# A change to a kernel

A Trainium2 kernel in Tile for eight cores. Each change is traced through the code before it is run; then its result is given, and at the end why.

## The inputs

From the reference program:

~~~python
D_MODEL = 2048
BATCH = 1
SEQ = 256
DEPTH = 1
CHUNK = 64
Q_BLOCK = 128
FOX_HEADS = 8
FOX_HEAD_DIM = 128
FOX_WIDTH = FOX_HEADS * FOX_HEAD_DIM
HG_HEADS = 8
HG_KEY_DIM = 128
HG_VAL_DIM = 128
HG_KW = HG_HEADS * HG_KEY_DIM
HG_VW = HG_HEADS * HG_VAL_DIM
PEER_HEADS = 8
PEER_NKEYS = 128
PEER_EXPERTS = PEER_NKEYS * PEER_NKEYS
PEER_DKEY = 256
PEER_HALF = PEER_DKEY // 2
PEER_TOPK = 16
PEER_TOK_BLOCK = 128
EPS = 1e-6
SPLIT_SIZES = (FOX_WIDTH, FOX_WIDTH, FOX_WIDTH, FOX_HEADS,
               HG_KW, HG_KW, HG_VW, HG_VW,
               D_MODEL, D_MODEL)
N_IN = sum(SPLIT_SIZES)
kernel_name = "fox_hgrn2_peer_gated_hybrid"
_drawn_inputs = setup_float32
def setup_float32(seed: int = 0) -> dict:
    key = jax.random.key(0)
    ks = jax.random.split(key, 16)
    f32 = jnp.float32
    nrm = lambda k, shape, s: (jax.random.normal(k, shape, f32) * s)
    return {
        "x": nrm(ks[0], (BATCH, SEQ, D_MODEL), 1.0),
        "norm1_g": 1.0 + nrm(ks[1], (DEPTH, D_MODEL), 0.02),
        "w_in": nrm(ks[2], (DEPTH, D_MODEL, N_IN), D_MODEL ** -0.5),
        "fox_f_bias": 2.0 + nrm(ks[3], (DEPTH, FOX_HEADS), 0.1),
        "hg_lb_logits": nrm(ks[4], (DEPTH + 1, HG_KW), 0.1),
        "hg_norm_g": 1.0 + nrm(ks[5], (DEPTH, HG_VW), 0.02),
        "w_a_up": nrm(ks[6], (DEPTH, FOX_WIDTH, D_MODEL), FOX_WIDTH ** -0.5),
        "w_b_up": nrm(ks[7], (DEPTH, HG_VW, D_MODEL), HG_VW ** -0.5),
        "w_o": nrm(ks[8], (DEPTH, D_MODEL, D_MODEL), D_MODEL ** -0.5),
        "norm2_g": 1.0 + nrm(ks[9], (DEPTH, D_MODEL), 0.02),
        "peer_wq": nrm(ks[10], (DEPTH, D_MODEL, PEER_HEADS * PEER_DKEY), D_MODEL ** -0.5),
        "peer_keys": nrm(ks[11], (DEPTH, PEER_HEADS, 2, PEER_NKEYS, PEER_HALF), PEER_HALF ** -0.5),
        "peer_u": nrm(ks[12], (DEPTH, PEER_EXPERTS, D_MODEL), D_MODEL ** -0.5),
        "peer_v": nrm(ks[13], (DEPTH, PEER_EXPERTS, D_MODEL), (PEER_HEADS * PEER_TOPK) ** -0.5),
        "norm_f_g": 1.0 + nrm(ks[14], (D_MODEL,), 0.02),
    }
def setup_float32(seed=0):
    import zlib
    import numpy as np
    out = dict(_drawn_inputs(seed))
    spreads = {}
    factors = {'norm1_g': 4.518,
     'fox_f_bias': 3.882,
     'hg_lb_logits': 8.0,
     'hg_norm_g': 21.357,
     'norm2_g': 64.0,
     'norm_f_g': 7.763}
    for name, (base, spread) in spreads.items():
        noise = np.random.default_rng([zlib.crc32(name.encode()), seed]).standard_normal(out[name].shape)
        drawn = base * np.exp(spread * noise) if base else spread * noise
        out[name] = __import__('jax').numpy.asarray(drawn.astype(out[name].dtype))
    for name, factor in factors.items():
        out[name] = (out[name] * factor).astype(out[name].dtype)
    return out
def setup_inputs():
    return {k: jnp.asarray(v).astype(jnp.bfloat16) for k, v in setup_float32(0).items()}
~~~

## The kernel

This version passes the check below. Parts that the changes do not touch are left out, as marked.

~~~python
from contextlib import ExitStack
import numpy as np
import ml_dtypes
import concourse.bass as bass
import concourse.tile as tile
from concourse import mybir
BF = mybir.dt.bfloat16
F32 = mybir.dt.float32
U8 = mybir.dt.uint8
U32 = mybir.dt.uint32
ALU = mybir.AluOpType
AF = mybir.ActivationFunctionType
AX = mybir.AxisListType
RG = [list(range(8))]
EPS = 1e-6
NEG = -1.0e30
S4, S8 = 24, 7
ALL = ("core_a", "core_b", "hbm")
def input_shard_spec():
    return {
        "hg_lb_logits": (None, ALL),
        "hg_norm_g": (None, ALL),
# ... lines 23 to 32 left out
def _tables():
    idx = np.arange(128)
    ident = np.eye(128)
# ... lines 36 to 40 left out
    cb = np.concatenate([ident, np.tile(idx[None], (128, 1)), cm, tri, sel], axis=1).astype(ml_dtypes.bfloat16)
    s, t = idx[:, None], idx[None]
    ms = []
# ... lines 44 to 47 left out
    cu = np.concatenate([np.concatenate([m, m], axis=1) for m in ms], axis=1).astype(np.uint8)
    return cb, cu
def kernel(tc, ins, outs):
    E = mybir.EngineType
    with tc.manual_schedule(engines={E.PE, E.Activation, E.DVE, E.SP, E.Pool}):
        _body(tc, ins, outs)
def _body(tc, ins, outs):
# ... lines 55 to 59 left out
    V, S, G, T = nc.vector, nc.scalar, nc.gpsimd, nc.tensor
    class Exchange:
        def __init__(self, dests):
            self.cm = tc.collective(replica_groups=RG, shared_outs=[d for d in dests], sems=len(dests))
            self.cc = self.cm.__enter__()
            self.n = 0
        def send(self, o, i, kind, pat, sizes=None):
            sem = self.cc.sems[self.n]
            self.n += 1
            inc = self.cc.remote_dma_broadcast_einops(o, i, remote_sem=sem, sizes=sizes, **{kind: pat})
            return sem, inc, o
        def wait(self, h):
            self.cc.wait_inc(h[0], h[1], acquire=[h[2]])
        def close(self):
            self.cm.__exit__(None, None, None)
    with ExitStack() as top:
# ... lines 76 to 80 left out
        def slot(shape, dt=BF, tag="s4", bufs=S4):
            nbig[0] += 1
            return big.tile(shape, dt, name=f"{tag}_{nbig[0]}", tag=tag, bufs=bufs)
        def s8(shape, dt=BF):
            return slot(shape, dt, "s8", S8)
        nps = [0]
        def ps(shape, dt=F32, tag="ps", bufs=6):
            nps[0] += 1
            return psum.tile(shape, dt, name=f"ps{nps[0]}", tag=tag, bufs=bufs)
        epa = ExitStack()
        pa = epa.enter_context(tc.sbuf_pool(name="pa", bufs=1, side="right"))
        cb = const.tile([128, 576], BF, name="cb")
        cu = pa.tile([128, 5, 2, 128], U8, name="cu")
        ident, iota, cmask = (cb[:, i * 128 : i * 128 + 128] for i in range(3))
        sel = [cb[:, 512:544], cb[:, 544:576]]
        loads = []
        def ld(out, in_, win=0, after=None):
            h = nc.sync.dma_start(out=out, in_=in_)
            for name in ([loads[-win]] if win else []) + ([after.ins.name] if after is not None else []):
                tc.add_manual_dep(
                    h.ins, name,
                    mybir.DependencyInfo(mybir.DependencyClass.Sync, mybir.DependencyReason.DATA),
                    reason="bounds the loads in flight",
                )
            loads.append(h.ins.name)
        xn = s8([128, 2, 2048])
        x0 = ins["x"][0]
        ld(xn[:, 0, :], x0[0:128, :])
        S.dma_start(out=cb[:], in_=cb_d[:, :])
        g1n = pa.tile([16, 128], BF, name="g1n")
        S.dma_start(out=g1n[:], in_=ins["norm1_g"][0].rearrange("(k p) -> k p", p=128))
        ld(xn[:, 1, :], x0[128:256, :])
        lbl = pa.tile([128, 2], BF, name="lbl")
        S.dma_start(out=lbl[:], in_=ins["hg_lb_logits"][:, :].rearrange("l k -> k l"))
        fb = pa.tile([128, 1], BF, name="fb")
        S.dma_start(out=fb[:], in_=ins["fox_f_bias"][:, :].to_broadcast([128, 1]))
        w0 = ins["w_in"][0].rearrange("(k p) n -> p k n", p=128)
        W = {}
        def wload(name, off, stride, n):
            t = slot([128, 16, n]) if n == 128 else s8([128, 16, n])
            for h in range(1 if n < 256 else 2):
                ks = slice(0, 16) if n < 256 else slice(h * 8, h * 8 + 8)
                ld(t[:, ks, :], w0[:, ks, bass.ds(pid * stride + off, n)])
            W[name] = t
        wload("hf", 3080 + 1024, 128, 128)
        wload("hq", 3080, 128, 128)
        wfv = pa.tile([128, 16, 129], BF, name="w_fv")
        ld(wfv[:, :, 0:128], w0[:, :, bass.ds(pid * 128 + 2048, 128)])
        ld(wfv[:, :, 128:129], w0[:, :, bass.ds(pid + 3072, 1)])
        wload("fq", 0, 128, 128)
        wload("fk", 1024, 128, 128)
        ld(cu[:].rearrange("p a b c -> p (a b c)"), cu_d[:, :])
        wload("hi", 3080 + 2048, 128, 128)
        wload("ga", 7176, 256, 256)
        gbc = pa.tile([128, 128], BF, name="gbc")
        ld(gbc[:], ins["hg_norm_g"][:, :].to_broadcast([128, 128]))
        wload("hg", 3080 + 3072, 128, 128)
        wload("gb", 9224, 256, 256)
        wa = slot([128, 8, 256])
        ld(wa[:], ins["w_a_up"][0].rearrange("(k p) n -> p k n", p=128))
        wb = slot([128, 8, 256])
        ld(wb[:], ins["w_b_up"][0].rearrange("(k p) n -> p k n", p=128))
        u0 = ins["peer_u"][0]
        v0 = ins["peer_v"][0]
        UN = {}
        def uload(i, win=2, after=None):
            UN[i] = slot([128, 2048])
            ld(UN[i][:], u0[i * 128 : i * 128 + 128, :], win=win, after=after)
        UT = {}
        def uhalf(i, g, act):
            if g == 0:
                UT[i] = slot([128, 16, 128])
            tp = ps([128, 8, 128], BF, tag="tr", bufs=2)
            for k in range(8):
                kk = g * 8 + k
                T.transpose(tp[:, k, :], UN[i][:, kk * 128 : kk * 128 + 128], ident)
            if act:
                S.copy(UT[i][:, g * 8 : g * 8 + 8, :], tp[:])
            else:
                V.tensor_copy(UT[i][:, g * 8 : g * 8 + 8, :], tp[:])
        def utrans(i):
            uhalf(i, 0, False)
            uhalf(i, 1, True)
        xo = long.tile([128, 2, 256], BF, name="xo")
        ld(xo[:], x0.rearrange("(t p) d -> p t d", p=128)[:, :, bass.ds(pid * 256, 256)])
        g2 = long.tile([128, 2], BF, name="g2")
        ld(g2[:], ins["norm2_g"][0].rearrange("(k p) -> p k", p=128))
        kn = long.tile([128, 2, 128], BF, name="kn")
        ld(kn[:], ins["peer_keys"][0, 0].rearrange("c n d -> n c d"))
        oaA = slot([128, 8, 256])
        obA = slot([128, 8, 256])
        mgA = [slot([128, 8, 256]) for _ in range(2)]
        hiA = [slot([128, 8, 256]) for _ in range(2)]
        ssA = long.tile([8, 256], F32, name="ssA")
        x1A = long.tile([128, 8, 64], BF, name="x1A")
        X1 = Exchange([oaA[:], obA[:], mgA[0][:], mgA[1][:], hiA[0][:], hiA[1][:], ssA[:], x1A[:]])
        neghalf = const.tile([128, 2], F32, name="neghalf")
        G.memset(neghalf[:], -0.5)
        onesf = const.tile([128, 128], F32, name="onesf")
        G.memset(onesf[:], 1.0)
        ones = const.tile([128, 1], BF, name="ones")
        G.memset(ones[:], 1.0)
        one_t = pa.tile([128, 256], F32, name="one_t")
        G.memset(one_t[:], 1.0)
        AT = pa.tile([128, 3, 128], BF, name="AT")
        G.memset(AT[:], 0.0)
        identf = const.tile([128, 128], F32, name="identf")
        G.tensor_copy(identf[:], ident)
        trif = pa.tile([128, 128], F32, name="trif")
        G.tensor_copy(trif[:], cb[:, 384:512])
        ident2 = const.tile([128, 128], BF, name="ident2")
        lbd = pa.tile([128, 1], F32, name="lbd")
        V.tensor_tensor(lbd[:], lbl[:, 0:1], lbl[:, 1:2], ALU.subtract)
        lb = pa.tile([128, 1], F32, name="lb")
        S.activation(lb[:], lbd[:], AF.Sigmoid)
        oml = pa.tile([128, 1], F32, name="oml")
        V.tensor_scalar(oml[:], lb[:], -1.0, 1.0, ALU.mult, ALU.add)
        noml = pa.tile([128, 1], F32, name="noml")
        V.tensor_scalar(noml[:], lb[:], 1.0, None, ALU.subtract)
        fbf = pa.tile([128, 1], F32, name="fbf")
        V.tensor_copy(fbf[:], fb[:])
        junk = slot([128, 2048])
        ss1 = pa.tile([128, 2], F32, name="ss1")
        for tt in range(2):
            S.activation(junk[:], xn[:, tt, :], AF.Square, accum_out=ss1[:, tt : tt + 1])
        g1p = ps([128, 16], BF)
        T.transpose(g1p[:], g1n[:], ident[:16, :16])
        g1T = pa.tile([128, 16], F32, name="g1T")
        V.tensor_copy(g1T[:], g1p[:])
        hT = s8([128, 16, 256])
        ms1 = pa.tile([128, 2], F32, name="ms1")
        rstd = pa.tile([128, 2], F32, name="rstd")
        for tt in range(2):
# ... lines 214 to 226 left out
        def z_cols(w, c0=0):
            p = ps([128, 256])
            for k in range(16):
                T.matmul(p[:], lhsT=w[:, k, c0 : c0 + 128], rhs=hT[:, k, :], start=k == 0, stop=k == 15)
            return p
        def z_rows(w, n):
            p = ps([128, 2, n])
            for tt in range(2):
                for k in range(16):
                    T.matmul(
                        p[:, tt, :], lhsT=hT[:, k, tt * 128 : tt * 128 + 128], rhs=w[:, k, :n],
                        start=k == 0, stop=k == 15,
                    )
            return p
        phf = ps([128, 256])
        rstdh = pa.tile([128, 2], F32, name="rstdh")
        dg = pa.tile([128, 2, 128], F32, name="dg")
# ... lines 244 to 252 left out
        rbc = pa.tile([128, 256], F32, name="rbc")
        V.tensor_copy(rbc[:], rbp[:])
        zhf = pa.tile([128, 256], F32, name="zhf")
        V.tensor_tensor(zhf[:], phf[:], rbc[:], ALU.mult)
        sgf = pa.tile([128, 256], F32, name="sgf")
# ... lines 258 to 260 left out
        fg = pa.tile([128, 256], F32, name="fg")
        V.tensor_scalar(fg[:], sgf[:], oml[:], lb[:], ALU.mult, ALU.add)
        kin = pa.tile([128, 256], F32, name="kin")
        V.tensor_scalar(kin[:], sgf[:], noml[:], oml[:], ALU.mult, ALU.add)
        p = z_cols(W["hq"])
        zhq = pa.tile([128, 256], F32, name="zhq")
        V.tensor_tensor(zhq[:], p[:], rbc[:], ALU.mult)
        sgq = pa.tile([128, 256], F32, name="sgq")
        S.activation(sgq[:], zhq[:], AF.Sigmoid)
        S.preload_act_table_set("natural_log_exp_and_others")
        logf = pa.tile([128, 256], F32, name="logf")
        S.activation(logf[:], fg[:], AF.Ln)
        b = pa.tile([128, 256], F32, name="b")
        V.tensor_tensor_scan(b[:], one_t[:], logf[:], 0.0, ALU.mult, ALU.add)
        pfv = z_rows(wfv, 129)
        zf = pa.tile([128, 2], F32, name="zf")
        V.tensor_tensor(zf[:], pfv[:, :, 128], rstd[:], ALU.mult)
        V.tensor_scalar(zf[:], zf[:], fbf[:], None, ALU.add)
        az = pa.tile([128, 2], F32, name="az")
# ... lines 280 to 282 left out
        zneg = pa.tile([128, 2], F32, name="zneg")
        V.tensor_scalar(zneg[:], zf[:], -1.0, 0.0, ALU.mult, ALU.max)
        qin = pa.tile([128, 256], F32, name="qin")
        G.tensor_tensor(qin[:], zhq[:], sgq[:], ALU.mult)
        fv = pa.tile([128, 2, 128], BF, name="fv")
        for tt in range(2):
            S.activation(fv[:, tt, :], pfv[:, tt, 0:128], AF.Copy, scale=rstd[:, tt : tt + 1])
        nlf = pa.tile([128, 2], F32, name="nlf")
        nlb = pa.tile([128, 2, 128], F32, name="nlb")
        LV = (128, 64, 32, 16, 8)
        DE = s8([128, 7, 256], F32)
        EE = s8([128, 7, 256], F32)
        XX = slot([128, 7, 256])
        def blk(ap, h):
            return ap.rearrange("p (n s h) -> p n s h", s=2, h=h)
        b8 = b[:].rearrange("p (n h) -> p n h", h=8)
        mid8 = b8[:, :, 3:4].to_broadcast([128, 32, 8])
        for li, h in enumerate(LV):
# ... lines 301 to 306 left out
            if li == 0:
                V.tensor_tensor(nlf[:], zneg[:], az[:], ALU.add)
                for tt in range(2):
                    G.tensor_scalar(nlb[:, tt, :], onesf[:], nlf[:, tt : tt + 1], None, ALU.mult)
# ... lines 311 to 318 left out
        SP = ps([128, 384])
        T.matmul(SP[:, 0:128], lhsT=ident, rhs=cmask, start=True, stop=False)
        T.matmul(SP[:, 256:384], lhsT=ident, rhs=cmask, start=False, stop=False)
        for o in (0, 128):
            T.matmul(SP[:, o : o + 128], lhsT=nlb[:, 0, :], rhs=trif[:], start=False, stop=False)
        T.matmul(SP[:, 256:384], lhsT=nlb[:, 0, :], rhs=onesf[:], start=False, stop=False)
        T.matmul(SP[:, 256:384], lhsT=nlb[:, 1, :], rhs=trif[:], start=False, stop=False)
        qT = pa.tile([128, 256], BF, name="qT")
        V.tensor_tensor(qT[:], p[:], rbc[:], ALU.mult)
        for li, h in enumerate(LV):
            ee, xx = blk(EE[:, li, :], h), blk(XX[:, li, :], h)
            V.tensor_tensor(xx[:, :, 1, :], ee[:, :, 1, :], blk(qin[:], h)[:, :, 1, :], ALU.mult)
            V.tensor_tensor(xx[:, :, 0, :], ee[:, :, 0, :], blk(kin[:], h)[:, :, 0, :], ALU.mult)
        G.tensor_tensor(XX[:, 5, :], EE[:, 5, :], qin[:], ALU.mult)
        G.tensor_tensor(XX[:, 6, :], EE[:, 6, :], kin[:], ALU.mult)
        p = z_cols(W["fk"])
        kT = pa.tile([128, 256], BF, name="kT")
        V.scalar_tensor_tensor(kT[:], p[:], 128.0**-0.5, rbc[:], ALU.mult, ALU.mult)
        phi = z_rows(W["hi"], 128)
        T.matmul(SP[:, 0:128], lhsT=qT[:, 0:128], rhs=kT[:, 0:128], start=False, stop=False)
        T.matmul(SP[:, 128:384], lhsT=qT[:, 128:256], rhs=kT[:], start=False, stop=True)
        pl0 = ps([128, 128])
        T.matmul(pl0[:], lhsT=XX[:, 0, 0:128], rhs=XX[:, 0, 128:256], start=True, stop=True)
        S.copy(AT[:, 2, :], pl0[:])
        spv = [SP[:, 0:128], SP[:, 128:384]]
        pes, lss, nms = {}, {}, {}
        for tt in (1, 0):
            n = 128 * (tt + 1)
            nm = pa.tile([128, 1], F32, name=f"nm{tt}")
            V.tensor_reduce(nm[:], spv[tt], axis=AX.X, op=ALU.max, negate=True)
            pes[tt] = pa.tile([128, 256], F32, name=f"pe{tt}")
            lss[tt] = pa.tile([128, 1], F32, name=f"ls{tt}")
            S.activation(pes[tt][:, :n], spv[tt], AF.Exp, bias=nm[:], accum_out=lss[tt][:])
        def score(m):
            pl = ps([128, 2, 128])
            lk, lq = (m + 1, m + 1) if m < 4 else (6, 5)
            for tt in range(2):
                c = slice(tt * 128, tt * 128 + 128)
                T.matmul(pl[:, tt, :], lhsT=XX[:, lk, c], rhs=XX[:, lq, c], start=True, stop=True)
            V.copy_predicated(AT[:, 0:2, :], cu[:, m, :, :], pl[:])
        score(0)
        score(1)
        score(2)
        score(3)
        for tt in (1, 0):
            n = 128 * (tt + 1)
            rl = pa.tile([128, 1], F32, name=f"rl{tt}")
            V.reciprocal(rl[:], lss[tt][:])
            nms[tt] = pa.tile([128, 256], BF, name=f"pn{tt}")
            V.tensor_scalar(nms[tt][:, :n], pes[tt][:, :n], rl[:], None, ALU.mult)
        score(4)
        hv = pa.tile([128, 2, 128], BF, name="hv")
        for tt in range(2):
            V.tensor_scalar(hv[:, tt, :], phi[:, tt, :], rstd[:, tt : tt + 1], None, ALU.mult)
        th = {}
        def gate_z(nme, ct):
            if nme not in th:
                th[nme] = (
                    slot([128, 2, 256], F32, "s2", 4),
                    slot([128, 2, 256], F32, "s2", 4),
                )
            z, t = th[nme]
            p = z_cols(W[nme], ct * 128)
            V.tensor_tensor(z[:, ct, :], p[:], rbc[:], ALU.mult)
            S.activation(t[:, ct, :], z[:, ct, :], AF.Tanh, scale=0.5)
        gate_z("ga", 0)
        pT = pa.tile([128, 3, 128], BF, name="pT")
        ptp = ps([128, 3, 128], BF, tag="tr", bufs=2)
        for tt in (1, 0):
            for kt in range(tt + 1):
                T.transpose(ptp[:, tt + kt, :], nms[tt][:, kt * 128 : kt * 128 + 128], ident)
        V.tensor_copy(pT[:], ptp[:])
        oa_p = ps([128, 256])
        T.matmul(oa_p[:, :128], lhsT=fv[:, 0, :], rhs=pT[:, 0, :], start=True, stop=True)
        T.matmul(oa_p[:, 128:], lhsT=fv[:, 0, :], rhs=pT[:, 1, :], start=True, stop=False)
        T.matmul(oa_p[:, 128:], lhsT=fv[:, 1, :], rhs=pT[:, 2, :], start=False, stop=True)
        oa = pa.tile([128, 256], BF, name="oa")
        S.copy(oa[:], oa_p[:])
        h_oa = X1.send(oaA[:], oa[:], "repeat", "R p f -> S p R f")
        po = ps([128, 2, 128])
        T.matmul(po[:, 0, :], lhsT=AT[:, 0, :], rhs=hv[:, 0, :], start=True, stop=True)
        T.matmul(po[:, 1, :], lhsT=AT[:, 2, :], rhs=hv[:, 0, :], start=True, stop=False)
        T.matmul(po[:, 1, :], lhsT=AT[:, 1, :], rhs=hv[:, 1, :], start=False, stop=True)
        sso = pa.tile([128, 2], F32, name="sso")
        for tt in range(2):
            S.activation(junk[:, :128], po[:, tt, :], AF.Square, accum_out=sso[:, tt : tt + 1])
        V.tensor_scalar(sso[:], sso[:], 1.0 / 128, EPS, ALU.mult, ALU.add)
        ro = pa.tile([128, 2], F32, name="ro")
        G.tensor_tensor(ro[:], sso[:], neghalf[:], ALU.pow)
        gate_z("ga", 1)
        p = z_rows(W["hg"], 128)
        thg = pa.tile([128, 2, 128], F32, name="thg")
        zg = pa.tile([128, 2, 128], F32, name="zg")
        gs = pa.tile([128, 2, 128], F32, name="gs")
        for tt in range(2):
            S.activation(thg[:, tt, :], p[:, tt, :], AF.Tanh, scale=rstdh[:, tt : tt + 1])
            V.scalar_tensor_tensor(zg[:, tt, :], p[:, tt, :], rstdh[:, tt : tt + 1], gbc[:], ALU.mult, ALU.mult)
        V.scalar_tensor_tensor(gs[:], thg[:], 1.0, zg[:], ALU.add, ALU.mult)
        ob = pa.tile([128, 2, 128], BF, name="ob")
        obp = ps([128, 256], BF)
        for tt in range(2):
            V.scalar_tensor_tensor(ob[:, tt, :], po[:, tt, :], ro[:, tt : tt + 1], gs[:, tt, :], ALU.mult, ALU.mult)
        gate_z("gb", 0)
        for tt in range(2):
            T.transpose(obp[:, tt * 128 : tt * 128 + 128], ob[:, tt, :], ident)
        obT = pa.tile([128, 256], BF, name="obT")
        ob_done = V.tensor_copy(obT[:], obp[:])
        wo = s8([128, 16, 256])
        wov = ins["w_o"][0].rearrange("(k p) n -> p k n", p=128)
        for h in range(2):
            ld(wo[:, h * 8 : h * 8 + 8, :], wov[:, h * 8 : h * 8 + 8, :], after=ob_done if h == 0 else None)
        h_ob = X1.send(obA[:], obT[:], "repeat", "R p f -> S p R f")
        gate_z("gb", 1)
        X1.wait(h_oa)
        X1.wait(h_ob)
        def up(w, oA, ct):
            p = ps([128, 256])
            for r in range(8):
                T.matmul(
                    p[:], lhsT=w[:, r, ct * 128 : ct * 128 + 128], rhs=oA[:, r, :],
                    start=r == 0, stop=r == 7,
                )
            return p
        m1, h_mg = [], []
        for ct in range(2):
            m = pa.tile([128, 256], F32, name=f"m1{ct}")
            p = up(wa, oaA, ct)
            V.scalar_tensor_tensor(m[:], th["ga"][1][:, ct, :], 1.0, p[:], ALU.add, ALU.mult)
            m1.append(m)
        for ct in range(2):
            m = pa.tile([128, 256], F32, name=f"m2{ct}")
            p = up(wb, obA, ct)
            V.scalar_tensor_tensor(m[:], th["gb"][1][:, ct, :], 1.0, p[:], ALU.add, ALU.mult)
            mg = pa.tile([128, 256], BF, name=f"mg{ct}")
            mg_done = V.tensor_tensor(mg[:], m1[ct][:], m[:], ALU.add)
            h_mg.append(X1.send(mgA[ct][:], mg[:], "repeat", "R p f -> S p R f"))
        epa.close()
        for h in h_mg:
            X1.wait(h)
        g2h = long.tile([128, 2], F32, name="g2h")
        V.tensor_scalar(g2h[:], g2[:], 0.5, None, ALU.mult)
        wq = s8([128, 16, 256])
        wqv = ins["peer_wq"][0].rearrange("(k p) n -> p k n", p=128)
        for h in range(2):
            ld(wq[:, h * 8 : h * 8 + 8, :], wqv[:, h * 8 : h * 8 + 8, :], after=mg_done if h == 0 else None)
        pb = top.enter_context(tc.sbuf_pool(name="pb", bufs=1, side="right", reuse_waits="tile"))
        x1s = pb.tile([128, 8, 64], BF, name="x1s")
        sq = pb.tile([128, 2, 256], BF, name="sq")
        px, h_hi = [], []
        for dt in range(2):
            p = ps([128, 256])
            for tt in range(2):
                T.matmul(
                    p[:, tt * 128 : tt * 128 + 128], lhsT=xo[:, tt, dt * 128 : dt * 128 + 128], rhs=ident2[:],
                    start=tt == 0, stop=False,
                )
            px.append(p)
        def wo_part(dt, ct):
            for r in range(8):
                T.matmul(
                    px[dt][:], lhsT=wo[:, 2 * r + ct, dt * 128 : dt * 128 + 128], rhs=mgA[ct][:, r, :],
                    start=False, stop=ct == 1 and r == 7,
                )
        def x1_out(dt):
            hi = pb.tile([128, 256], BF, name=f"hi{dt}")
            hi_done = V.tensor_scalar(hi[:], px[dt][:], g2h[:, dt : dt + 1], None, ALU.mult)
            S.activation(sq[:, dt, :], px[dt][:], AF.Square, scale=0.5)
            h_hi.append(X1.send(hiA[dt][:], hi[:], "repeat", "R p f -> S p R f"))
            V.tensor_scalar(
                x1s[:].rearrange("p s (d t r) -> p d t s r", d=2, t=2)[:, dt],
                px[dt][:].rearrange("p (t s r) -> p t s r", t=2, s=8),
                0.5, None, ALU.mult,
            )
            return hi_done
# ... lines 493 to 498 left out
        for i in range(8):
            uload(i, after=hi_done if i == 0 else None)
        ssp = ps([1, 256])
        for dt in range(2):
            T.matmul(ssp[:], lhsT=ones[:], rhs=sq[:, dt, :], start=dt == 0, stop=dt == 1)
        ssr = pb.tile([1, 256], F32, name="ssr")
        S.copy(ssr[:], ssp[:])
        h_ss = X1.send(ssA[:], ssr[:], "repeat", "R p f -> S (R p) f")
        h_x1 = X1.send(x1A[:], x1s[:], "rearrange", "R p S f -> S p R f")
        for h in (*h_hi, h_ss, h_x1):
            X1.wait(h)
        X1.close()
        kTk = long.tile([128, 2, 128], BF, name="kTk")
        kp = ps([128, 2, 128], BF)
        for c in range(2):
            T.transpose(kp[:, c, :], kn[:, c, :], ident)
        V.tensor_copy(kTk[:], kp[:])
        qh = pb.tile([128, 2, 256], BF, name="qh")
        ql = pb.tile([128, 2, 256], BF, name="ql")
        pq = [ps([128, 256]) for _ in range(2)]
        for ct in range(2):
            for c in range(2):
                for r in range(8):
                    T.matmul(
                        pq[c][:], lhsT=wq[:, 2 * r + ct, c * 128 : c * 128 + 128], rhs=hiA[ct][:, r, :],
                        start=ct == 0 and r == 0, stop=ct == 1 and r == 7,
                    )
        for c in range(2):
            S.copy(qh[:, c, :], pq[c][:])
            V.tensor_tensor(ql[:, c, :], pq[c][:], qh[:, c, :], ALU.subtract)
        utrans(0)
        utrans(1)
        for i in range(8, 16):
            uload(i)
        gf = pb.tile([32, 2048], BF, name="gf")
        ld(gf[:], ins["norm_f_g"][None, :].to_broadcast([32, 2048]))
        Vt = {}
        def vload(i):
            Vt[i] = slot([128, 2048])
            ld(Vt[i][:], v0[i * 128 : i * 128 + 128, :], win=2)
        for i in range(3):
            vload(i)
        rt = pb.tile([128, 96], BF, name="rt")
        Gr = s8([128, 8, 512])
        FO = s8([128, 2, 2048])
        rcv = [pb.tile([128, 2, 512], BF, name=f"rcv{dc}") for dc in range(4)]
        rfA = pb.tile([128, 2, 1], F32, name="rfA")
        X2 = Exchange(
            [rt[:], Gr[:]]
            + [rcv[dc][:].rearrange("p a b -> p (a b)") for dc in range(4)]
            + [FO[:, :, dc * 512 : dc * 512 + 512] for dc in range(4)]
            + [rfA[:]]
        )
        r2tp = ps([128, 2])
        for tt in range(2):
            T.matmul(r2tp[:, tt : tt + 1], lhsT=ssA[:, tt * 128 : tt * 128 + 128], rhs=onesf[:8, 0:1], start=True, stop=True)
        r2t = pb.tile([128, 2], F32, name="r2t")
        V.tensor_scalar(r2t[:], r2tp[:], 1.0 / 2048, EPS, ALU.mult, ALU.add)
        G.tensor_tensor(r2t[:], r2t[:], neghalf[:], ALU.pow)
        sps = []
        for tt in range(2):
            tsl = slice(tt * 128, tt * 128 + 128)
            sp = ps([128, 2, 128])
            for c in range(2):
                T.matmul(sp[:, c, :], lhsT=qh[:, c, tsl], rhs=kTk[:, c, :], start=True, stop=False)
                T.matmul(sp[:, c, :], lhsT=ql[:, c, tsl], rhs=kTk[:, c, :], start=False, stop=True)
            sps.append(sp)
        d2 = pb.tile([128, 2, 128], F32, name="d2")
        r2p = ps([128, 256])
        r2b = pb.tile([128, 256], F32, name="r2b")
        rsrc = pb.tile([16, 8, 96], BF, name="rsrc")
        R = [dict() for _ in range(2)]
        def rt_tile(name, shape, dt=F32):
            for tt in range(2):
                R[tt][name] = pb.tile(shape, dt, name=f"{name}{tt}")
# ... lines 574 to 590 left out
        def route():
# ... lines 592 to 669 left out
            for tt in range(2):
                rp = ps([16, 3, 128], BF)
                for j in range(3):
                    T.transpose(rp[:, j, :], R[tt]["pk"][:, j, :], ident)
                V.tensor_copy(
                    rsrc[:].rearrange("p s (j t r) -> p t j s r", j=3, t=2)[:, tt],
                    rp[:].rearrange("p j (s r) -> p j s r", s=8),
                )
            X2.wait(X2.send(rt[:], rsrc[:], "rearrange", "R p S f -> S (R p) f"))
            yield
            rtf = pb.tile([128, 96], F32, name="rtf")
            V.tensor_copy(rtf[:], rt[:])
            OJ = s8([128, 32, 128])
            OI = s8([128, 32, 128])
            Gs = s8([128, 8, 512])
            gsv = Gs[:].rearrange("p s (i t) -> p t s i", t=32)
            for q in range(8):
                for j in range(4):
                    t = q * 4 + j
                    V.tensor_scalar(OJ[:, t, :], iota, rtf[:, 32 + t : 33 + t], None, ALU.is_equal)
                    (G if j == 3 else V).tensor_scalar(
                        OI[:, t, :], iota, rtf[:, t : t + 1], rtf[:, 64 + t : 65 + t], ALU.is_equal, ALU.mult
                    )
                if q % 2 == 1:
                    yield
                    for qq in (q - 1, q):
                        gp = ps([128, 4, 128])
                        for j in range(4):
                            t = qq * 4 + j
                            T.matmul(gp[:, j, :], lhsT=OJ[:, t, :], rhs=OI[:, t, :], start=True, stop=True)
                        S.copy(gsv[:, qq * 4 : qq * 4 + 4].rearrange("p t s i -> p t (s i)"), gp[:])
            X2.wait(X2.send(Gr[:], Gs[:], "rearrange", "R p S f -> S p R f"))
            yield
        steps = route()
        H = s8([128, 16, 256])
        hz = {}
        def hid(i, ks):
            i2, ii = divmod(i, 2)
            if i not in hz:
                hz[i] = hz[i - 1] if ii else ps([128, 2, 256])
            p = hz[i]
            for k in ks:
                T.matmul(
                    p[:, ii, :], lhsT=UT[i][:, k, :], rhs=hiA[k % 2][:, k // 2, :],
                    start=k == 0, stop=k == 15,
                )
        zs = {}
        def hid_scale(i2):
            zs[i2] = slot([128, 2, 256], F32, "s2", 4)
            V.tensor_tensor(zs[i2][:], hz[i2 * 2][:], r2b[:].unsqueeze(1).to_broadcast([128, 2, 256]), ALU.mult)
        def hid_act(i2):
            S.activation(H[:, i2 * 2 : i2 * 2 + 2, :], zs[i2][:], AF.Gelu_apprx_tanh)
        A = None
        grv = Gr[:].rearrange("p q (i t r) -> p t i q r", i=16, t=2)
        hv5 = H[:].rearrange("p i (t q r) -> p t i q r", t=2, q=8)
        def gate(i0, n, e=V):
            for tt in range(2):
                isl = slice(i0, i0 + n)
                e.tensor_tensor(av5[:, tt, isl], hv5[:, tt, isl], grv[:, tt, isl], ALU.mult)
        nsteps = [3, 2, 1, 1, 1, 0, 1, 0, 1, 1, 1, 1, 1, 0, 0, 0]
        for i in range(16):
            act = i < 11
            if i + 2 < 16:
                uhalf(i + 2, 0, act)
            hid(i, range(8))
            if i + 2 < 16:
                uhalf(i + 2, 1, True)
            hid(i, range(8, 16))
            if i + 3 < 16:
                vload(i + 3)
            for _ in range(nsteps[i]):
                next(steps, None)
            if i % 2 == 1:
                hid_scale(i // 2)
                if i == 3:
                    hid_act(0)
                if i >= 3:
                    hid_act(i // 2)
            if i == 14:
                A = s8([128, 16, 256])
                av5 = A[:].rearrange("p i (t q r) -> p t i q r", t=2, q=8)
                gate(0, 4)
                gate(4, 4, G)
                gate(8, 4)
        for _ in steps:
# ... lines 755 to 757 left out
        ssf = pb.tile([32, 8], F32, name="ssf")
        fj = pb.tile([32, 256], BF, name="fj")
        rf = pb.tile([32, 1], F32, name="rf")
        def vhalf(dc, tt, snd):
            p = ps([128, 512])
            for i in range(16):
                T.matmul(
                    p[:], lhsT=A[:, i, tt * 128 : tt * 128 + 128], rhs=Vt[i][:, dc * 512 : dc * 512 + 512],
                    start=i == 0, stop=i == 15,
                )
            if tt == 0:
                V.tensor_copy(snd[:, tt, :], p[:])
            else:
                V.tensor_copy(snd[:, tt, 0:256], p[:, 0:256])
                S.copy(snd[:, tt, 256:512], p[:, 256:512])
        def finish(dc):
            rc = rcv[dc]
            fin = slot([32, 512], BF, "fin", 2)
            pp = [ps([32, 256]) for _ in range(2)]
            for h in range(2):
                for kk in range(2):
                    d = dc * 4 + h * 2 + kk
                    T.matmul(
                        pp[h][:, kk * 128 : kk * 128 + 128], lhsT=x1A[:, d // 2, (d % 2) * 32 : (d % 2) * 32 + 32],
                        rhs=ident, start=kk == 0, stop=False,
                    )
            for h in range(2):
                c = slice(h * 256, h * 256 + 256)
                T.matmul(pp[h][:], lhsT=sel[0], rhs=rc[:, 0, c], start=False, stop=False)
                T.matmul(pp[h][:], lhsT=sel[1], rhs=rc[:, 1, c], start=False, stop=True)
            for h in range(2):
                S.activation(fj[:], pp[h][:], AF.Square, accum_out=ssf[:, dc * 2 + h : dc * 2 + h + 1])
            for h in (1, 0):
                c = slice(h * 256, h * 256 + 256)
                V.tensor_tensor(fin[:, c], pp[h][:], gf[:, dc * 512 + h * 256 : dc * 512 + h * 256 + 256], ALU.mult)
            done.append(
                X2.send(FO[:, :, dc * 512 : dc * 512 + 512], fin[:], "repeat", "R (t p) f -> S (R p) t f", {"t": 2})
            )
            if dc == 3:
                V.tensor_reduce(rf[:], ssf[:], axis=AX.X, op=ALU.add)
                V.tensor_scalar(rf[:], rf[:], 1.0 / 2048, EPS, ALU.mult, ALU.add)
                G.tensor_tensor(rf[:], rf[:], neghalf[:32, :1], ALU.pow)
                done.append(X2.send(rfA[:], rf[:], "repeat", "R (t p) f -> S (R p) t f", {"t": 2}))
        done = []
        for dc in range(4):
            snd = slot([128, 2, 512], BF, "s2", 4)
            vhalf(dc, 0, snd)
            if dc:
                finish(dc - 1)
            vhalf(dc, 1, snd)
            h = X2.send(
                rcv[dc][:].rearrange("p a b -> p (a b)"), snd[:].rearrange("p a b -> p (a b)"),
                "rearrange", "R (S p) f -> S (R p) f",
            )
# ... lines 812 to 817 left out
        OO = s8([128, 2, 2048])
        for tt in range(2):
            for h in range(2):
                c = slice(h * 1024, h * 1024 + 1024)
                if h == 0:
                    V.tensor_scalar(OO[:, tt, c], FO[:, tt, c], rfA[:, tt, :], None, ALU.mult)
# ... lines 824 to 828 left out
~~~

## The check

Each version is built for the chip and then run in the instruction-level simulator with its race detector on. The run must end, and the outputs must be finite and agree with the reference within bounds. A version can fail by a data race, a semaphore race, a deadlock, NaN or inf, wrong values, a read of memory that it has not written, or a refusal by the build. The simulator fills memory that was never written with NaN and refuses most reads of bytes that still belong to an earlier tile. Tile gives a tile its slot at its first write; tiles of one tag take their slots in the order in which the code first writes them, while other ready work may be reordered; a deadlock over slots is found when the kernel is built.

## Change 1, to the kernel above

~~~diff
--- before.py
+++ after.py
@@ -143,21 +143,36 @@
         u0 = ins["peer_u"][0]
         v0 = ins["peer_v"][0]
         UN = {}
-        def uload(i, win=2, after=None):
+        DT = (12, 13, 14, 15)
+        def uload(i, after=None):
             UN[i] = slot([128, 2048])
-            ld(UN[i][:], u0[i * 128 : i * 128 + 128, :], win=win, after=after)
+            u = u0[i * 128 : i * 128 + 128, :]
+            if i in DT:
+                uv = u.rearrange("(m j) (a f) -> a j m f", m=4, a=4)
+                for a in range(4):
+                    ld(UN[i][a * 32 : a * 32 + 32, :].rearrange("p (m f) -> p m f", m=4), uv[a], win=8)
+            else:
+                ld(UN[i][:], u, win=2, after=after)
         UT = {}
         def uhalf(i, g, act):
             if g == 0:
                 UT[i] = slot([128, 16, 128])
             tp = ps([128, 8, 128], BF, tag="tr", bufs=2)
+            un = UN[i][:].rearrange("p (r k i) -> p k r i", r=8, k=16)
             for k in range(8):
-                kk = g * 8 + k
-                T.transpose(tp[:, k, :], UN[i][:, kk * 128 : kk * 128 + 128], ident)
+                T.transpose(tp[:, k, :], un[:, g * 8 + k], ident)
             if act:
                 S.copy(UT[i][:, g * 8 : g * 8 + 8, :], tp[:])
             else:
                 V.tensor_copy(UT[i][:, g * 8 : g * 8 + 8, :], tp[:])
+        def ublocks(i, ms):
+            if i not in UT:
+                UT[i] = slot([128, 16, 128])
+            for m in ms:
+                V.transpose(
+                    UT[i][:].rearrange("p k (m j) -> p m k j", m=4)[:, m],
+                    UN[i][:, m * 512 : m * 512 + 512].rearrange("p (b k i) -> p k b i", b=2, k=16),
+                )
         def utrans(i):
             uhalf(i, 0, False)
             uhalf(i, 1, True)
@@ -337,9 +352,17 @@
         phi = z_rows(W["hi"], 128)
         T.matmul(SP[:, 0:128], lhsT=qT[:, 0:128], rhs=kT[:, 0:128], start=False, stop=False)
         T.matmul(SP[:, 128:384], lhsT=qT[:, 128:256], rhs=kT[:], start=False, stop=True)
-        pl0 = ps([128, 128])
-        T.matmul(pl0[:], lhsT=XX[:, 0, 0:128], rhs=XX[:, 0, 128:256], start=True, stop=True)
-        S.copy(AT[:, 2, :], pl0[:])
+        pl0 = ps([128, 3, 128])
+        T.matmul(pl0[:, 2, :], lhsT=XX[:, 0, 0:128], rhs=XX[:, 0, 128:256], start=True, stop=True)
+        pls = [ps([128, 2, 2, 128]) for _ in range(2)]
+        for m in range(5):
+            lk, lq = (m + 1, m + 1) if m < 4 else (6, 5)
+            for tt in range(2):
+                c = slice(tt * 128, tt * 128 + 128)
+                T.matmul(
+                    pl0[:, tt, :] if m == 4 else pls[m // 2][:, m % 2, tt, :],
+                    lhsT=XX[:, lk, c], rhs=XX[:, lq, c], start=True, stop=True,
+                )
         spv = [SP[:, 0:128], SP[:, 128:384]]
         pes, lss, nms = {}, {}, {}
         for tt in (1, 0):
@@ -350,23 +373,19 @@
             lss[tt] = pa.tile([128, 1], F32, name=f"ls{tt}")
             S.activation(pes[tt][:, :n], spv[tt], AF.Exp, bias=nm[:], accum_out=lss[tt][:])
         def score(m):
-            pl = ps([128, 2, 128])
-            lk, lq = (m + 1, m + 1) if m < 4 else (6, 5)
-            for tt in range(2):
-                c = slice(tt * 128, tt * 128 + 128)
-                T.matmul(pl[:, tt, :], lhsT=XX[:, lk, c], rhs=XX[:, lq, c], start=True, stop=True)
-            V.copy_predicated(AT[:, 0:2, :], cu[:, m, :, :], pl[:])
+            V.copy_predicated(AT[:, 0:2, :], cu[:, m, :, :], pl0[:, 0:2, :] if m == 4 else pls[m // 2][:, m % 2])
         score(0)
         score(1)
-        score(2)
-        score(3)
         for tt in (1, 0):
             n = 128 * (tt + 1)
             rl = pa.tile([128, 1], F32, name=f"rl{tt}")
             V.reciprocal(rl[:], lss[tt][:])
             nms[tt] = pa.tile([128, 256], BF, name=f"pn{tt}")
             V.tensor_scalar(nms[tt][:, :n], pes[tt][:, :n], rl[:], None, ALU.mult)
+        score(2)
+        score(3)
         score(4)
+        V.tensor_copy(AT[:, 2, :], pl0[:, 2, :])
         hv = pa.tile([128, 2, 128], BF, name="hv")
         for tt in range(2):
             V.tensor_scalar(hv[:, tt, :], phi[:, tt, :], rstd[:, tt : tt + 1], None, ALU.mult)
@@ -382,6 +401,7 @@
             V.tensor_tensor(z[:, ct, :], p[:], rbc[:], ALU.mult)
             S.activation(t[:, ct, :], z[:, ct, :], AF.Tanh, scale=0.5)
         gate_z("ga", 0)
+        gate_z("ga", 1)
         pT = pa.tile([128, 3, 128], BF, name="pT")
         ptp = ps([128, 3, 128], BF, tag="tr", bufs=2)
         for tt in (1, 0):
@@ -405,18 +425,25 @@
         V.tensor_scalar(sso[:], sso[:], 1.0 / 128, EPS, ALU.mult, ALU.add)
         ro = pa.tile([128, 2], F32, name="ro")
         G.tensor_tensor(ro[:], sso[:], neghalf[:], ALU.pow)
-        gate_z("ga", 1)
-        p = z_rows(W["hg"], 128)
+        phg = []
+        for tt in range(2):
+            p = ps([128, 128])
+            for k in range(16):
+                T.matmul(
+                    p[:], lhsT=hT[:, k, tt * 128 : tt * 128 + 128], rhs=W["hg"][:, k, :],
+                    start=k == 0, stop=k == 15,
+                )
+            phg.append(p)
         thg = pa.tile([128, 2, 128], F32, name="thg")
         zg = pa.tile([128, 2, 128], F32, name="zg")
         gs = pa.tile([128, 2, 128], F32, name="gs")
         for tt in range(2):
-            S.activation(thg[:, tt, :], p[:, tt, :], AF.Tanh, scale=rstdh[:, tt : tt + 1])
-            V.scalar_tensor_tensor(zg[:, tt, :], p[:, tt, :], rstdh[:, tt : tt + 1], gbc[:], ALU.mult, ALU.mult)
-        V.scalar_tensor_tensor(gs[:], thg[:], 1.0, zg[:], ALU.add, ALU.mult)
+            S.activation(thg[:, tt, :], phg[tt][:], AF.Tanh, scale=rstdh[:, tt : tt + 1])
+            V.scalar_tensor_tensor(zg[:, tt, :], phg[tt][:], rstdh[:, tt : tt + 1], gbc[:], ALU.mult, ALU.mult)
         ob = pa.tile([128, 2, 128], BF, name="ob")
-        obp = ps([128, 256], BF)
-        for tt in range(2):
+        obp = ps([128, 256], BF, tag="tr", bufs=2)
+        for tt in range(2):
+            V.scalar_tensor_tensor(gs[:, tt, :], thg[:, tt, :], 1.0, zg[:, tt, :], ALU.add, ALU.mult)
             V.scalar_tensor_tensor(ob[:, tt, :], po[:, tt, :], ro[:, tt : tt + 1], gs[:, tt, :], ALU.mult, ALU.mult)
         gate_z("gb", 0)
         for tt in range(2):
@@ -458,9 +485,9 @@
         g2h = long.tile([128, 2], F32, name="g2h")
         V.tensor_scalar(g2h[:], g2[:], 0.5, None, ALU.mult)
         wq = s8([128, 16, 256])
-        wqv = ins["peer_wq"][0].rearrange("(k p) n -> p k n", p=128)
-        for h in range(2):
-            ld(wq[:, h * 8 : h * 8 + 8, :], wqv[:, h * 8 : h * 8 + 8, :], after=mg_done if h == 0 else None)
+        wqv = ins["peer_wq"][0].rearrange("(r k i) n -> r i k n", r=8, k=16)
+        for r in range(8):
+            ld(wq[r * 16 : r * 16 + 16], wqv[r], after=mg_done if r == 0 else None)
         pb = top.enter_context(tc.sbuf_pool(name="pb", bufs=1, side="right", reuse_waits="tile"))
         x1s = pb.tile([128, 8, 64], BF, name="x1s")
         sq = pb.tile([128, 2, 256], BF, name="sq")
@@ -483,7 +510,7 @@
             hi = pb.tile([128, 256], BF, name=f"hi{dt}")
             hi_done = V.tensor_scalar(hi[:], px[dt][:], g2h[:, dt : dt + 1], None, ALU.mult)
             S.activation(sq[:, dt, :], px[dt][:], AF.Square, scale=0.5)
-            h_hi.append(X1.send(hiA[dt][:], hi[:], "repeat", "R p f -> S p R f"))
+            h_hi.append(X1.send(hiA[dt][:], hi[:], "repeat", "R (k i) f -> S (R i) k f", {"k": 8}))
             V.tensor_scalar(
                 x1s[:].rearrange("p s (d t r) -> p d t s r", d=2, t=2)[:, dt],
                 px[dt][:].rearrange("p (t s r) -> p t s r", t=2, s=8),
@@ -516,18 +543,17 @@
         qh = pb.tile([128, 2, 256], BF, name="qh")
         ql = pb.tile([128, 2, 256], BF, name="ql")
         pq = [ps([128, 256]) for _ in range(2)]
-        for ct in range(2):
+        for k0 in (0, 8):
             for c in range(2):
-                for r in range(8):
+                for k in range(k0, k0 + 8):
                     T.matmul(
-                        pq[c][:], lhsT=wq[:, 2 * r + ct, c * 128 : c * 128 + 128], rhs=hiA[ct][:, r, :],
-                        start=ct == 0 and r == 0, stop=ct == 1 and r == 7,
+                        pq[c][:], lhsT=wq[:, k, c * 128 : c * 128 + 128], rhs=hiA[k // 8][:, k % 8, :],
+                        start=k == 0, stop=k == 15,
                     )
         for c in range(2):
             S.copy(qh[:, c, :], pq[c][:])
             V.tensor_tensor(ql[:, c, :], pq[c][:], qh[:, c, :], ALU.subtract)
         utrans(0)
-        utrans(1)
         for i in range(8, 16):
             uload(i)
         gf = pb.tile([32, 2048], BF, name="gf")
@@ -710,7 +736,7 @@
             p = hz[i]
             for k in ks:
                 T.matmul(
-                    p[:, ii, :], lhsT=UT[i][:, k, :], rhs=hiA[k % 2][:, k // 2, :],
+                    p[:, ii, :], lhsT=UT[i][:, k, :], rhs=hiA[k // 8][:, k % 8, :],
                     start=k == 0, stop=k == 15,
                 )
         zs = {}
@@ -727,13 +753,20 @@
                 isl = slice(i0, i0 + n)
                 e.tensor_tensor(av5[:, tt, isl], hv5[:, tt, isl], grv[:, tt, isl], ALU.mult)
         nsteps = [3, 2, 1, 1, 1, 0, 1, 0, 1, 1, 1, 1, 1, 0, 0, 0]
+        DV = {5: [(12, (0, 1))], 6: [(12, (2, 3)), (13, (0, 1))], 7: [(13, (2, 3))],
+              11: [(14, (0,))], 12: [(14, (1, 2, 3)), (15, (0,))], 13: [(15, (1, 2, 3))]}
         for i in range(16):
             act = i < 11
-            if i + 2 < 16:
-                uhalf(i + 2, 0, act)
+            pe = [i + 1] if i < 3 else [4, 5] if i == 3 else [i + 2]
+            pe = [q for q in pe if q < 16 and q not in DT]
+            for q in pe[:-1]:
+                uhalf(q, 0, act)
+                uhalf(q, 1, True)
+            if pe:
+                uhalf(pe[-1], 0, act)
             hid(i, range(8))
-            if i + 2 < 16:
-                uhalf(i + 2, 1, True)
+            if pe:
+                uhalf(pe[-1], 1, True)
             hid(i, range(8, 16))
             if i + 3 < 16:
                 vload(i + 3)
@@ -745,6 +778,8 @@
                     hid_act(0)
                 if i >= 3:
                     hid_act(i // 2)
+            for q, ms in DV.get(i, ()):
+                ublocks(q, ms)
             if i == 14:
                 A = s8([128, 16, 256])
                 av5 = A[:].rearrange("p i (t q r) -> p t i q r", t=2, q=8)
~~~

### Trace

1. The diff, hunk by hunk.
   - `uload` drops `win`; tiles 12 to 15 load as four 32-partition pieces. `uhalf` takes strided columns. `ublocks` adds DVE transposes. All use tag "s4".
   - The score matmuls move together into `pl0` [128,3,128] and two `pls` [128,2,2,128], tag "ps" (6 banks).
   - `score` only selects now, and the `AT[:, 2, :]` copy moves to DVE.
   - `gate_z("ga", 1)` moves up; `phg` becomes two tiles; `obp` moves to tag "tr"; `gs` is made per half.
   - `wq` loads as eight 16-partition pieces. The `hi` send changes its pattern to `{"k": 8}`. `pq` and `hid` index `hiA[k // 8][:, k % 8]`.
   - `utrans(1)` goes; the `pe` and `DV` schedules replace the two-ahead one.

2. Do all contraction orders agree? Sender R's `hi` for dt has partition p = k*16+i, so its global row is R*256 + dt*128 + k*16 + i. `"R (k i) f -> S (R i) k f"` puts it at partition R*16+i, column k. Index kk = dt*8+k therefore means row r*256 + kk*16 + i.
   `wqv` is `"(r k i) n -> r i k n"`, written to `wq[r * 16 : r * 16 + 16]`: the same row at the same partition. For kk=0, 9 and 15 the readers take hiA[0][:,0], hiA[1][:,1] and hiA[1][:,7], which match.
   In `uhalf`, `un[:, kk]` lists columns r*256 + kk*16 + i in (r,i) order, so output partition r*16+i holds that row. Equal again. The three operands agree.

3. Is the DVE path the same layout? `uv` puts u[m*32+j, a*512+f] at UN[a*32+j, m*512+f]. For block m and index k the input lists f = b*256 + k*16 + i in (b,i) order, 32 values. A 32×32 transpose within partition group a writes partition a*32 + b*16 + i, column j. With r = 2a+b this is r*16+i, and the row is a*512+b*256+k*16+i = r*256+k*16+i. The output view `"p k (m j) -> p m k j"` places it at expert m*32+j.
   Last case: a=3, b=1, i=15 gives partition 127, and k=15 gives d = 1536+256+240+15 = 2047. The Trainium skill describes DVE transpose as independent 32×32 blocks, SBUF to SBUF, which is what is needed here. Operands are bf16 with three free dims in and two out, 512 elements each. Correct values.

4. Does every UT exist before `hid` reads it? UT0 comes from `utrans(0)`. `pe` at i=0,1,2 is 1,2,3; at 3 it is 4 and 5; at 4 to 9 it is 6 to 11; from 10 on i+2 lies in DT or past 15, so it is empty. UT12 gets blocks 0,1 at i=5 and 2,3 at 6; UT13 0,1 at 6 and 2,3 at 7; UT14 0 at 11 and 1,2,3 at 12; UT15 0 at 12 and 1,2,3 at 13. All 16 have four blocks or two halves, each before its `hid`. Nothing is read unwritten.

5. Can tag "s4" (24 slots) lock up? Live tiles in code order: two hiA, UN0-15, UT0 and Vt0-2 make 22, and UN0 is finished after `utrans(0)`, so 21. At i=0, UT1 makes 22, UN1 leaves, UT0 leaves, Vt3 enters: 21. At i=3, UT4 and UT5 come while UN4, UN5 and UT3 leave and Vt6 enters: 21. At i=5, UT12 makes 22. At i=6, UT8 makes 23, UN8 and UT6 leave, Vt9 enters (22), UN12 leaves, UT13 enters: 22. At i=7, UT9 peaks at 23 and the end is 21. At i=9: 2 + UN14,15 + UT10-13 + Vt0-12 = 21. At i=12, Vt15 and UT15 end at 22. The maximum is 23, and each release precedes the taker in code. No cycle.

6. Do the load windows bind wrongly? For tile 12 the first piece depends on `loads[-8]`, an earlier load; so do all others. `after` is passed only for i=0, which takes the else branch. Dependencies point backward only.

7. PSUM at the scores. `pl0` is 1536 bytes and each `pls` 2048, one bank each. Live at `pls[1]`: SP, phi, pl0, pls0, pls1, five of six; the `fk` tile is done with at `kT`. The `ga` products take the sixth and then one freed by the exps or selects, all earlier in code. `obp` in "tr" takes 512 bytes of a 2 KiB slot after `ptp`.
   Does a later start=True in pl0's bank harm `pl0[:, 2, :]`? The Trainium skill says first_mm clears bits and not data, and every matmul here is a single start-stop group. The earlier results survive.
   DVE reads of a bank that PE writes: all writes precede the reads in code, and Tile orders same-bank pairs.

8. Does AT change? `score(0)` to `score(4)` keep their order on DVE, with masks `cu[:, m]` and the same level pairs. m=4 reads XX[:,6] and XX[:,5], written by GpSimd before these matmuls in code. `AT[:, 2, :]` is copied before `po` reads it, fp32 PSUM to bf16 SBUF, legal on DVE.

9. `phg`, `gs`, `ob`: each tt slice of `gs` is written just before `ob` reads it, from `thg` and `zg` of the same tt. Live PSUM of tag "ps" there, in code order, is po and two phg: three. `gate_z("ga", 1)` needs hT, rbc and `th["ga"]`, all present. The s2 order is unchanged.

10. Is the new send legal? It splits source partitions into a free dim of the destination. The Trainium skill warns that a DMA access pattern stepping partitions in a later dim mis-addresses. The `FO` send, `"R (t p) f -> S (R p) t f"` with t=2, makes the same kind of split, so the helper has to break it by partition; k=8 gives pieces of 16 partitions, the same piece size as there. Waits use the returned count `h[1]`. The inside of the helper is not visible; no printed line contradicts this.

11. Is the strided PE operand legal? `un[:, k]` is [128,8,16] with partition as dim 0 and steps 256 and 1; out is 128 wide with 128 partitions. The element counts match. A builder check on rank is not visible.

12. Left-out lines (route, the lines before the uloads) show no use of a changed name that can be judged. The riskiest new access is the `hi` send with its 16-row regrouping, closed by the row formula of step 2. No fault was found; the remaining risk is a builder shape check on the transposes. The forecast is a pass.

Verdict before the run: it passes the check (chance of passing: 80 in 100).

### Result

The version was refused by the build.

~~~text
AssertionError: matmul: the stationary operand (lhsT) lowers to [[2048, 128], [256, 8], [1, 16]], which must be a [K, M] pattern with exactly one free dimension (got 3 dims including the partition dim); slice or rearrange lhsT so its free dims merge (the compiler back end: "RHS AP can only have one free dimension")
~~~

## Trying a fix

The message's `[[2048, 128], [256, 8], [1, 16]]` is `un[:, g * 8 + k]`: 128 partitions, then eight runs of 16 columns at step 256. The new line `T.transpose(tp[:, k, :], un[:, g * 8 + k], ident)` makes it the stationary operand, where one free dimension is allowed; 16 columns do not reach the next run, so nothing merges. The regrouped row r*256 + kk*16 + i forces this. A repair has to give one-step columns and the same row order to `wq`, `hiA` and both transposes. Row k*128 + p does so; permuting every U load instead would cut runs to 16 elements. The vector-engine tiles stay, with pieces loaded in that order. The `ublocks` input also had three free dimensions against the output's two; both now have two.

~~~diff
--- before.py
+++ after.py
@@ -149,7 +149,11 @@
             u = u0[i * 128 : i * 128 + 128, :]
             if i in DT:
-                uv = u.rearrange("(m j) (a f) -> a j m f", m=4, a=4)
-                for a in range(4):
-                    ld(UN[i][a * 32 : a * 32 + 32, :].rearrange("p (m f) -> p m f", m=4), uv[a], win=8)
+                uv = u.rearrange("(m j) (k a i) -> m a j k i", m=4, k=16, a=4)
+                for m in range(4):
+                    for a in range(4):
+                        ld(
+                            UN[i][a * 32 : a * 32 + 32, m * 512 : m * 512 + 512].rearrange("p (k i) -> p k i", k=16),
+                            uv[m, a], win=8,
+                        )
             else:
                 ld(UN[i][:], u, win=2, after=after)
@@ -159,7 +163,7 @@
                 UT[i] = slot([128, 16, 128])
             tp = ps([128, 8, 128], BF, tag="tr", bufs=2)
-            un = UN[i][:].rearrange("p (r k i) -> p k r i", r=8, k=16)
             for k in range(8):
-                T.transpose(tp[:, k, :], un[:, g * 8 + k], ident)
+                kk = g * 8 + k
+                T.transpose(tp[:, k, :], UN[i][:, kk * 128 : kk * 128 + 128], ident)
             if act:
                 S.copy(UT[i][:, g * 8 : g * 8 + 8, :], tp[:])
@@ -172,5 +176,5 @@
                 V.transpose(
                     UT[i][:].rearrange("p k (m j) -> p m k j", m=4)[:, m],
-                    UN[i][:, m * 512 : m * 512 + 512].rearrange("p (b k i) -> p k b i", b=2, k=16),
+                    UN[i][:, m * 512 : m * 512 + 512].rearrange("p (k i) -> p k i", k=16),
                 )
         def utrans(i):
@@ -486,7 +490,7 @@
         V.tensor_scalar(g2h[:], g2[:], 0.5, None, ALU.mult)
         wq = s8([128, 16, 256])
-        wqv = ins["peer_wq"][0].rearrange("(r k i) n -> r i k n", r=8, k=16)
-        for r in range(8):
-            ld(wq[r * 16 : r * 16 + 16], wqv[r], after=mg_done if r == 0 else None)
+        wqv = ins["peer_wq"][0].rearrange("(k p) n -> p k n", p=128)
+        for h in range(2):
+            ld(wq[:, h * 8 : h * 8 + 8, :], wqv[:, h * 8 : h * 8 + 8, :], after=mg_done if h == 0 else None)
         pb = top.enter_context(tc.sbuf_pool(name="pb", bufs=1, side="right", reuse_waits="tile"))
         x1s = pb.tile([128, 8, 64], BF, name="x1s")
@@ -511,5 +515,5 @@
             hi_done = V.tensor_scalar(hi[:], px[dt][:], g2h[:, dt : dt + 1], None, ALU.mult)
             S.activation(sq[:, dt, :], px[dt][:], AF.Square, scale=0.5)
-            h_hi.append(X1.send(hiA[dt][:], hi[:], "repeat", "R (k i) f -> S (R i) k f", {"k": 8}))
+            h_hi.append(X1.send(hiA[dt][:], hi[:], "repeat", "R p f -> S p R f"))
             V.tensor_scalar(
                 x1s[:].rearrange("p s (d t r) -> p d t s r", d=2, t=2)[:, dt],
@@ -544,10 +548,10 @@
         ql = pb.tile([128, 2, 256], BF, name="ql")
         pq = [ps([128, 256]) for _ in range(2)]
-        for k0 in (0, 8):
+        for ct in range(2):
             for c in range(2):
-                for k in range(k0, k0 + 8):
+                for r in range(8):
                     T.matmul(
-                        pq[c][:], lhsT=wq[:, k, c * 128 : c * 128 + 128], rhs=hiA[k // 8][:, k % 8, :],
-                        start=k == 0, stop=k == 15,
+                        pq[c][:], lhsT=wq[:, 2 * r + ct, c * 128 : c * 128 + 128], rhs=hiA[ct][:, r, :],
+                        start=ct == 0 and r == 0, stop=ct == 1 and r == 7,
                     )
         for c in range(2):
@@ -737,5 +741,5 @@
             for k in ks:
                 T.matmul(
-                    p[:, ii, :], lhsT=UT[i][:, k, :], rhs=hiA[k // 8][:, k % 8, :],
+                    p[:, ii, :], lhsT=UT[i][:, k, :], rhs=hiA[k % 2][:, k // 2, :],
                     start=k == 0, stop=k == 15,
                 )
~~~

Each PE transpose now takes 128 adjacent columns, one free dimension. The vector-engine path puts row k*128 + a*32 + i at partition a*32 + i, the same order as `wq` and `hiA`. Tiles 12 to 15 now take 16 loads each, 64 in all, in 64-byte runs; their window dependencies still point backward and the slot counts are unchanged. What could still fail is a builder rule for the multi-dimensional vector-engine transpose, or a later fault in the score or schedule hunks, which the refusal may have hidden. Chance of passing: 77 in 100.

The patched version passed the check.

The run confirms the cure: every PE transpose again takes adjacent columns, and the vector-engine transposes of tiles 12 to 15 stay. No order is added beyond a narrower window: eight pieces are now half a tile, before two tiles. The regrouped rows of `wq` and `hi` are given up, and so are the 512-element load runs, now 32. The other hunks passed together, none tested alone; the patched version was not run on a chip.

## Why change 1 failed

The deciding rule, one free dimension for a stationary operand, comes from the message. It reaches a transpose because the Trainium skill gives a PE transpose as a matmul, `out = in.T @ identity`, with the data stationary. Before the change, `UN[i][:, kk * 128 : kk * 128 + 128]` kept to it: one run of 128 columns with step 1. In code order the first call to break it is likely the one in `utrans(0)`, since the message names no call.

On a chip. The build refuses this version, so no program exists and nothing reaches a chip.

The trace in hindsight. Step 11 went wrong. It wrote the right shape, "`un[:, k]` is [128,8,16] with partition as dim 0 and steps 256 and 1", then accepted it because the element counts matched, adding "A builder check on rank is not visible." Step 12 named "a builder shape check on the transposes" as the remaining risk and still forecast a pass.

The printed code showed the difference: the removed line gave the PE 128 adjacent columns, and the new view cannot merge to one step. On TensorE, the Trainium skill, in its limits for Fast Weight Load, speaks of the weights' column step as a single number, with chunks 32 steps apart. That hints at one step; the rule itself is taken from the message. Step 12 also called the `hi` send the riskiest new access, when the operand of step 11 was riskier.

The row formula in steps 2 and 3 recounts correctly, but no run tests it, since the patched version drops it. The slot order of step 5 is unchanged there, and it built without a deadlock.

To carry over. When a change feeds a PE transpose or matmul a rearranged stationary operand, write out its step and count pairs and check that the free dims merge into one; matching element counts do not show this.
